# A change to a kernel

A Trainium2 kernel in Tile. Each change is traced through the code before it is run; then its result is given, and at the end why.

## The inputs

From the reference program:

~~~python
D_MODEL = 1024
BATCH = 1
SEQ = 512
DEPTH = 2
CHUNK = 64
Q_BLOCK = 128
ROPE_THETA = 10000.0
NORM_EPS = 1e-6
F32 = jnp.float32
SSM_HEAD_DIM = 64
SSM_HEADS = D_MODEL // SSM_HEAD_DIM
SSM_INNER = SSM_HEADS * SSM_HEAD_DIM
SSM_STATE = 128
SSM_GROUPS = 2
CONV_WIDTH = 4
SSM_CONV_CH = SSM_INNER + 2 * SSM_GROUPS * SSM_STATE
DIFF_HEAD_DIM = 64
DIFF_HEADS = D_MODEL // (2 * DIFF_HEAD_DIM)
DIFF_WIDTH = DIFF_HEADS * 2 * DIFF_HEAD_DIM
EVEN_SIZES = (SSM_INNER, SSM_CONV_CH, SSM_HEADS, DIFF_WIDTH, DIFF_WIDTH, DIFF_WIDTH)
EVEN_IN = SSM_INNER + SSM_CONV_CH + SSM_HEADS + 3 * DIFF_WIDTH
EVEN_MIX = SSM_INNER + DIFF_WIDTH
S5_WIDTH = D_MODEL // 2
S5_GROUP = 16
S5_GROUPS = S5_WIDTH // S5_GROUP
S5_STATE = 64
MLA_HEADS = 8
MLA_NOPE = 64
MLA_ROPE = 32
MLA_V = 64
MLA_Q_RANK = 384
MLA_KV_RANK = 256
MLA_WIDTH = MLA_HEADS * MLA_V
ODD_SIZES = (S5_WIDTH, MLA_Q_RANK, MLA_KV_RANK, MLA_ROPE)
ODD_IN = S5_WIDTH + MLA_Q_RANK + MLA_KV_RANK + MLA_ROPE
~~~

The reference program's inputs, by name, type and shape:

~~~text
x: float32 [1, 512, 1024]
positions: int32 [1, 512]
norm_mix: float32 [2, 1024]
ev_w_in: float32 [1, 1024, 5648]
ev_conv_w: float32 [1, 4, 1536]
ev_conv_b: float32 [1, 1536]
ev_dt_bias: float32 [1, 16]
ev_a_log: float32 [1, 16]
ev_d_skip: float32 [1, 16]
ev_gate_norm: float32 [1, 1024]
ev_lambdas: float32 [1, 4, 64]
ev_subln: float32 [1, 128]
ev_w_out: float32 [1, 2048, 1024]
od_w_in: float32 [1, 1024, 1184]
od_lam_re: float32 [1, 32, 64]
od_lam_im: float32 [1, 32, 64]
od_log_step: float32 [1, 32]
od_b_re: float32 [1, 32, 64, 16]
od_b_im: float32 [1, 32, 64, 16]
od_c_re: float32 [1, 32, 16, 64]
od_c_im: float32 [1, 32, 16, 64]
od_d_skip: float32 [1, 512]
od_w_glu: float32 [1, 512, 512]
od_b_glu: float32 [1, 512]
od_q_norm: float32 [1, 384]
od_w_uq: float32 [1, 384, 768]
od_kv_norm: float32 [1, 256]
od_w_ukv: float32 [1, 256, 1024]
od_w_out: float32 [1, 1024, 1024]
norm_ffn: float32 [2, 1024]
ffn_gate: float32 [2, 1024, 2816]
ffn_up: float32 [2, 1024, 2816]
ffn_down: float32 [2, 2816, 1024]
norm_final: float32 [1024]
~~~

## The kernel

This version passes the check below. Parts that the changes do not touch are left out, as marked.

~~~python
import math
from contextlib import ExitStack
import numpy as np
import concourse.bass as bass
import concourse.tile as tile
from concourse import mybir
from concourse._compat import with_exitstack
F32 = mybir.dt.float32
F32R = mybir.dt.float32r
BF16 = mybir.dt.bfloat16
I32 = mybir.dt.int32
AF = mybir.ActivationFunctionType
# ... lines 13 to 15 left out
P = 128
T = 512
# ... lines 18 to 98 left out
def _bc(ap, shape, axis):
    return ap.unsqueeze(axis).broadcast_to(shape)
class Trunk:
# ... lines 102 to 107 left out
    def pool(self, ctx, name, bufs=1, space=None):
# ... lines 109 to 119 left out
    def ps(self, tag):
        return self.t(self.pp[tag], [P, T], tag)
# ... lines 122 to 125 left out
        raw = self.t(self.wraw, [P, 2048], "raw")
# ... lines 127 to 129 left out
    def wsplit(self, raw, o, nk, cw, keep=None):
# ... lines 131 to 204 left out
        held, self.held = self.held, None
        for evac, ps in held:
            evac(ps)
    def drive(self, items):
        us = [x for x in items if isinstance(x, dict)]
        nxt = {id(u): v for u, v in zip(us, us[1:])}
        seen = set()
        for u in us:
            if u["keep"] is None or u["keep"] not in seen:
                self.left[u["key"]] = self.left.get(u["key"], 0) + 1
            seen.add(u["keep"])
        self.order = list(self.left)
        self.prep(us[0])
        for x in items:
            if isinstance(x, dict):
                if id(x) in nxt:
                    self.prep(nxt[id(x)])
                self.fetch()
                self.compute(x)
            else:
                x()
        self.flush()
# ... lines 227 to 272 left out
    def rstd_tm(self, acc, n, tag="rs", pre=None, scale=1.0):
# ... lines 274 to 288 left out
    def rstd_row(self, rtm, dst=None):
        nc = self.nc
        ps = self.sm_tile()
        for b in range(4):
            nc.tensor.matmul(ps[:, b * P:(b + 1) * P], lhsT=rtm[:, b:b + 1].broadcast_to([P, P]), rhs=self.ident,
# ... lines 294 to 326 left out
    def setup(self):
# ... lines 328 to 330 left out
        pad = self.pool(ctx, "pad")
        self.hp = self.pool(ctx, "hp")
        self.xnp = self.pool(ctx, "xnp")
        self.tmp = self.pool(ctx, "tmp")
        self.wraw = self.pool(ctx, "wraw", 2)
        self.whl = self.pool(ctx, "whl", 2)
        nc.gpsimd.memset(self.t(pad, [P, PAD], "pad")[:, 0:1], 0.0)
        self.pp = {n: self.pool(ctx, "ps_" + n, b, PSUM) for n, b in (("mm", 2), ("sc", 2), ("tp", 2), ("po", 2))}
        self.n_unit = 0
        self.raws, self.kept, self.left = {}, {}, {}
        self.queue, self.held = [], None
        self.cst_sb = self.t(cp, [P, NCST], "cst")
        self.par_sb = self.t(cp, [P, NPAR], "par")
        nc.scalar.dma_start(out=self.par_sb, in_=self.a["par"])
        nc.scalar.dma_start(out=self.cst_sb, in_=self.a["cst"])
        self.ident = self.cst("ident")
        self.ones = self.t(cp, [P, P], "ones")
        nc.gpsimd.memset(self.ones, 1.0)
        self.mrow = self.t(cp, [1, P], "mrow", BF16)
        nc.gpsimd.memset(self.mrow[:, 0:64], 1.0)
        nc.gpsimd.memset(self.mrow[:, 64:128], 0.0)
        self.nrow = self.t(cp, [1, 64], "nrow", BF16)
        nc.gpsimd.memset(self.nrow, NEG)
        self.rowb = self.t(cp, [P, 32], "rowb")
        nc.scalar.dma_start(out=self.rowb, in_=self.a["rowp"].broadcast_to([P, 32]))
        self.sel = self.t(cp, [64, 16], "sel", F32R)
        nc.scalar.copy(out=self.sel, in_=self.cst("sel")[0:64, :])
        self.halfpi = self.t(cp, [P, 1], "hpi")
        nc.gpsimd.memset(self.halfpi, math.pi / 2)
        self.h = [self.t(self.hp, [P, T], f"h{i}") for i in range(KD)]
        self.xn = [None] * KD
        nc.sync.dma_start(out=self.h[0], in_=self.a["xt"][0:P, :])
    def load_x(self):
        nc = self.nc
        for i in range(KD):
            if i:
                nc.sync.dma_start(out=self.h[i], in_=self.a["xt"][i * P:(i + 1) * P, :])
            if i == 3:
                self.raws["bc0"] = self.wload("bc0")
        for i in range(KD):
            self.xn[i] = self.split_x(self.xnp, f"x{i}", self.h[i], self.par("nm0", i))
    def first_squares(self, sq):
        nc = self.nc
        for i in range(KD):
            nc.scalar.activation(out=sq[i], in_=self.h[i], func=AF.Square)
            if i % 2:
                nc.vector.tensor_tensor(out=sq[i], in0=sq[i], in1=sq[i - 1], op=ALU.add)
                if i > 1:
                    nc.vector.tensor_tensor(out=sq[i], in0=sq[i], in1=sq[i - 2], op=ALU.add)
        return {"acc": sq[KD - 1]}
    @staticmethod
    def run(gen):
        for _ in gen:
            pass
    def turns(self, f, ang, tmp, w=T, pool=False):
        v = self.nc.vector
        e = self.nc.gpsimd if pool else v
        hi, lo, g, r = tmp
        v.tensor_copy(out=hi, in_=ang)
        hf = hi.bitcast(F32)
        e.tensor_tensor(out=lo, in0=ang, in1=hf, op=ALU.subtract)
        for n, (src, c) in enumerate(((hf, INV2PI[0]), (lo, INV2PI[0]), (hf, INV2PI[1]))):
            yield
            v.tensor_scalar(out=g, in0=src, scalar1=c, scalar2=None, op0=ALU.mult)
            v.tensor_scalar(out=r, in0=g, scalar1=MAGIC, scalar2=MAGIC, op0=ALU.add, op1=ALU.subtract)
            if n == 0:
                e.tensor_tensor(out=f, in0=g, in1=r, op=ALU.subtract)
            else:
                e.tensor_tensor(out=g, in0=g, in1=r, op=ALU.subtract)
                e.tensor_tensor(out=f, in0=f, in1=g, op=ALU.add)
        yield
        v.scalar_tensor_tensor(out=f, in0=lo, scalar=INV2PI[1], in1=f, op0=ALU.mult, op1=ALU.add)
        v.scalar_tensor_tensor(out=f, in0=ang, scalar=INV2PI[2], in1=f, op0=ALU.mult, op1=ALU.add)
        self.wrap(f, r, pool)
    def wrap(self, f, r, pool=False):
        v = self.nc.vector
        e = self.nc.gpsimd if pool else v
        v.tensor_scalar(out=r, in0=f, scalar1=MAGIC, scalar2=MAGIC, op0=ALU.add, op1=ALU.subtract)
        e.tensor_tensor(out=f, in0=f, in1=r, op=ALU.subtract)
        v.tensor_scalar(out=f, in0=f, scalar1=-0.4999999, scalar2=0.4999999, op0=ALU.max, op1=ALU.min)
# ... lines 411 to 419 stand in the diff
        self.sincos(cos, cos, sin, sg, tmp[1])
    def sincos(self, f, cos, sin, sg, tmp):
        nc = self.nc
        nc.scalar.activation(out=sin, in_=f, func=AF.Sin, scale=sg)
        nc.scalar.activation(out=tmp, in_=f, func=AF.Abs)
        nc.scalar.activation(out=cos, in_=tmp, func=AF.Sin, bias=self.halfpi, scale=-2.0 * math.pi)
    def even(self, E):
        nc, a = self.nc, self.a
        V, A, G, PE = nc.vector, nc.scalar, nc.gpsimd, nc.tensor
        ident = self.ident
        xs8 = lambda: self.xn
        ctx = ExitStack()
        sp = ssp = None
        def t2(tag, dt=F32, bufs=None):
            return self.t(sp, [P, T], tag, dt, bufs)
        def sm(tag, w=64, dt=F32, bufs=None):
            return self.t(ssp, [P, w], "s_" + tag, dt, bufs)
        def start():
            nonlocal sp, ssp
            sp, ssp = self.pool(ctx, "ev"), self.pool(ctx, "evs")
            self.load_x()
            self.held = []
        def first_norm():
            E["st"] = self.first_squares([t2(x) for x in ("hs00", "hs01", "hs02", "hs10", "hs11", "hs12", "fx0",
                                                          "fx1")])
            E["mask"] = sm("mask", P)
            nc.sync.dma_start(out=E["mask"], in_=a["mask"])
            self.norm_done(E)
            self.rope = {n: self.t(self.cp, [P, T], "rope_" + n) for n in ("cos", "sin")}
            tq = [t2("qa0", F32R if i == 2 else F32, 2) for i in range(2)]
            tq += [t2("qa1", F32R if i == 0 else F32, 2) for i in range(2)] + [t2("eb1")]
            E["rope"] = self.rope_tables(self.rope["cos"], self.rope["sin"], self.cst("if64"), self.cst("sg64"), tq, True)
        def rope_step():
            next(E["rope"], None)
        def ropes():
            for n in ("cos", "sin"):
                V.tensor_tensor(out=self.rope[n], in0=self.rope[n], in1=E["rbc"], op=ALU.mult)
        def raw_tile():
            return self.t(ssp, [P, T + 4], "qraw", bufs=2)
        def lam():
            lp = sm("lp", 2)
            V.memset(lp, 0.0)
            lam4 = self.par("lam", 0, 4)
            V.tensor_tensor(out=lp[0:64, :], in0=lam4[0:64, 0:4:2], in1=lam4[0:64, 1:4:2], op=ALU.mult)
            psl = self.sm_tile()
            PE.matmul(psl[:, 0:2], lhsT=self.ones, rhs=lp, start=True, stop=True)
            le = sm("le", 2)
            A.activation(out=le, in_=psl[:, 0:2], func=AF.Exp)
            E["nlam"] = sm("nlam", 1)
            V.scalar_tensor_tensor(out=E["nlam"], in0=le[:, 1:2], scalar=-LAM_INIT, in1=le[:, 0:1], op0=ALU.add,
                                   op1=ALU.subtract)
        def ev_dt(_, ps):
            E["dt16"] = t2("eb0")[0:16, :]
            A.copy(out=E["dt16"], in_=ps[:16, :])
            self.later(1, steps1)
            self.later(5, steps2)
            self.later(6, steps3)
        def steps1():
            psd = self.sm_tile()
            for b in range(4):
                PE.transpose(psd[:, b * 16:(b + 1) * 16], E["dt16"][:, b * P:(b + 1) * P], ident[0:16, 0:16])
            xv = sm("xv")
            for b in range(4):
                V.scalar_tensor_tensor(out=xv[:, b * 16:(b + 1) * 16], in0=psd[:, b * 16:(b + 1) * 16],
                                       scalar=E["rtm"][:, b:b + 1], in1=self.rowb[:, 0:16], op0=ALU.mult,
                                       op1=ALU.add)
            e, w, z, z2, pl = (sm(n) for n in ("e", "w", "z", "z2", "pl"))
            V.scalar_tensor_tensor(out=w, in0=xv, scalar=-1.0, in1=xv, op0=ALU.mult, op1=ALU.min)
            A.activation(out=e, in_=w, func=AF.Exp)
            V.tensor_scalar(out=w, in0=e, scalar1=2.0, scalar2=None, op0=ALU.add)
            V.reciprocal(out=w, in_=w)
            V.tensor_tensor(out=z, in0=e, in1=w, op=ALU.mult)
            V.tensor_tensor(out=z2, in0=z, in1=z, op=ALU.mult)
            V.tensor_scalar(out=pl, in0=z2, scalar1=2.0 / 17, scalar2=2.0 / 15, op0=ALU.mult, op1=ALU.add)
            for c in (13, 11, 9, 7, 5, 3, 1):
                V.tensor_tensor(out=pl, in0=pl, in1=z2, op=ALU.mult)
                V.tensor_scalar(out=pl, in0=pl, scalar1=2.0 / c, scalar2=None, op0=ALU.add)
            V.tensor_tensor(out=pl, in0=pl, in1=z, op=ALU.mult)
            dtm = E["dtm"] = sm("dtm")
            V.scalar_tensor_tensor(out=dtm, in0=xv, scalar=0.0, in1=pl, op0=ALU.max, op1=ALU.add)
# ... lines 500 to 583 left out
        def head_decay(h, eb):
            ps = self.ps("sc")
            PE.matmul(ps, lhsT=self.sel[:, h:h + 1].broadcast_to([64, P]), rhs=E["acsr"], start=True, stop=True)
# ... lines 587 to 601 left out
        def pair_out(i, eb, ms):
# ... lines 603 to 607 left out
            for c in range(4):
                for hh in range(2):
                    co = ((2 * i + hh) % 8) * 64
                    PE.matmul(py[hh * 64:hh * 64 + 64, c * P:(c + 1) * P], lhsT=xdt[g][c][:, co:co + 64],
                              rhs=ms[hh][:, c * P:(c + 1) * P], start=True, stop=True)
# ... lines 613 to 640 left out
        W = {}
# ... lines 642 to 645 left out
                    ps = self.ps("mm" if p or half else "sc")
# ... lines 647 to 711 left out
        def scores(hd, qb):
            (qa, q2), (k1, k2) = qs[hd], ks[hd]
            if qb == 3:
                W["ss", hd] = sm("ss", 8, bufs=2)
            ss = W["ss", hd]
            n = (qb + 1) * P
            qsl = slice(qb * P, (qb + 1) * P)
            nm = sm("nmx", 2, bufs=2)
            pp = W["pp", hd, qb] = [t2(((("md1", "xs7"), ("hs12", "pp1")) if hd > 2 else (("md1", "fx0"), ("fx1", "pp1")))[c][qb % 2])
                                    for c in range(2)]
            for c in range(2):
# ... lines 723 to 726 left out
                A.activation(out=pp[c][:, :n], in_=ps[:, :n], func=AF.Exp, bias=nm[:, c:c + 1],
                             accum_out=ss[:, 2 * qb + c:2 * qb + c + 1])
            rr = sm("rr", 1, bufs=2)
            V.reciprocal(out=rr, in_=ss[:, 2 * qb + 1:2 * qb + 2])
            V.scalar_tensor_tensor(out=rr, in0=ss[:, 2 * qb:2 * qb + 1], scalar=E["nlam"], in1=rr, op0=ALU.mult,
                                   op1=ALU.mult)
            V.scalar_tensor_tensor(out=pp[0][:, :n], in0=pp[1][:, :n], scalar=rr, in1=pp[0][:, :n], op0=ALU.mult,
                                   op1=ALU.add)
        def flip(hd, qb):
            n = (qb + 1) * P
            pp = W["pp", hd, qb]
            tp = self.sm_tile()
            for kb in range(qb + 1):
                PE.transpose(tp[:, kb * P:(kb + 1) * P], pp[0][:, kb * P:(kb + 1) * P], ident)
            pt = W["pt", hd, qb] = t2(("eb1", "hs11")[qb % 2])
            A.copy(out=pt[:, :n], in_=tp[:, :n])
        def attend(hd, qb):
            if qb == 3:
                W["po", hd] = self.ps("po")
                W["sq", hd] = sm("sq", 4, bufs=2)
            po, s2, pt = W["po", hd], W["sq", hd], W["pt", hd, qb]
            qsl = slice(qb * P, (qb + 1) * P)
            for kb in range(qb + 1):
                o = (kb % 2) * 256 + (hd % 2) * P
                PE.matmul(po[:, qsl], lhsT=pt[:, kb * P:(kb + 1) * P], rhs=vt[hd - hd % 2 + kb // 2][:, o:o + P],
                          start=kb == 0, stop=kb == qb)
            junk = sm("junk", P)
            A.activation(out=junk[:, 0:P], in_=po[:, qsl], func=AF.Square, accum_out=s2[:, qb:qb + 1])
            if qb > 0:
                return
            ss = W["ss", hd]
# ... lines 758 to 766 left out
            o = W["o", hd] = t2("eb0")
            V.tensor_tensor(out=o.rearrange("p (b d) -> p b d", b=4), in0=po.rearrange("p (b d) -> p b d", b=4),
                            in1=_bc(fac, [P, 4, P], 2), op=ALU.mult)
        def attend_end(hd):
            o = W["o", hd]
# ... lines 772 to 794 left out
        items = [start] + self.units("dt", 1, xs8, ev_dt, tags=mt) + [first_norm]
        items += self.units("bc", 4, xs8, ev_xbc, 1, tags=mt, j0=8)
        rs = rope_step
        items += ux[:2] + [L(bc_work, 0), rs] + ux[2:3] + [rs] + ux[3:4] + [L(bc_work, 1), rs]
        items += ux[4:5] + [rs, mask_rows] + self.weave(ux[5:], [L(make_xdt, 0, 0), rs] + [L(make_xdt, 0, c) for c in (1, 2, 3)])
# ... lines 800 to 807 left out
        for hd in range(8):
            for qb in (3, 2, 1, 0):
                steps.append((hd, qb))
# ... lines 811 to 858 left out
        items, j0 = [], 0
# ... lines 860 to 893 left out
            ps = self.ps("mm")
# ... lines 895 to 922 left out
    def finish(self, hf):
# ... lines 924 to 932 left out
        r = self.rsqrt_small(ms, 2, "rs")
# ... lines 934 to 961 left out
    def s5_prep(self, sp, tp):
# ... lines 963 to 966 left out
        raw = self.t(tp, [P, 4, 16, 16], "bcraw")
# ... lines 968 to 1032 left out
        S["tt"], S["rc"], S["rs"] = [None] * 4, [None] * 4, [None] * 4
# ... lines 1034 to 1053 left out
        for Q in range(4):
            q0 = 4 * Q
            e = [self.t(tp, [P, 4, 4, 32], f"p_e{ri}") for ri in range(2)]
            cx = [self.t(sp, [P, 4, 5, 32], f"cx{ri}{Q}") for ri in range(2)]
            for x in e + cx:
                V.memset(x, 0.0)
            yield from expand(e, lambda j: co[:, 0, j, q0:q0 + 4], lambda j: co[:, 1, j, q0:q0 + 4], 4,
                   [raw[:, 0, q0:q0 + 4, :], raw[:, 1, q0:q0 + 4, :]], False)
            yield
            yield from expand(cx, lambda j: pw[:, 0, j, q0:q0 + 4], lambda j: pw[:, 1, j, q0:q0 + 4], 5,
                   [raw[:, 2, q0:q0 + 4, :], raw[:, 3, q0:q0 + 4, :]], True)
            yield
            for ri in range(2):
                ps = self.sm_tile()
                for q in range(4):
                    PE.transpose(ps[:, q * P:(q + 1) * P], e[ri][:, q].rearrange("p i c -> p (i c)"), self.ident)
                S["b"][ri][Q] = self.t(sp, [P, T], f"b{ri}{Q}")
                A.copy(out=S["b"][ri][Q], in_=ps)
                S["cx"][ri][Q] = cx[ri]
            pk = self.sm_tile()
            for ri in range(2):
                for q in range(4):
                    PE.matmul(pk[32 * q:32 * q + 32, 0:P], lhsT=e[ri][:, q, 3, :],
                              rhs=cx[ri][:, q, 0:4, :].rearrange("p j c -> p (j c)"), start=ri == 0, stop=ri == 1)
            tt = S["tt"][Q] = self.t(sp, [P, 4, P], f"tt{Q}")
            G.memset(tt, 0.0)
            for i in range(4):
                for q in range(4):
                    A.copy(out=tt[32 * i:32 * i + 32, q, 32 * i:P], in_=pk[32 * q:32 * q + 32, 0:P - 32 * i])
            yield
            c_, s_ = self.t(sp, [P, 4, P], f"rc{Q}"), self.t(sp, [P, 4, P], f"rs{Q}")
            ci = _bc(cidx, [P, 4, P], 1)
            V.tensor_tensor(out=s_, in0=_bc(f4h.bitcast(F32)[:, q0:q0 + 4], [P, 4, P], 2), in1=ci, op=ALU.mult)
            V.tensor_scalar(out=c_, in0=s_, scalar1=MAGIC, scalar2=MAGIC, op0=ALU.add, op1=ALU.subtract)
            V.tensor_tensor(out=s_, in0=s_, in1=c_, op=ALU.subtract)
            V.tensor_tensor(out=c_, in0=_bc(f4l[:, q0:q0 + 4], [P, 4, P], 2), in1=ci, op=ALU.mult)
            V.tensor_tensor(out=c_, in0=c_, in1=s_, op=ALU.add)
            self.wrap(c_, s_)
            yield
            rt = self.t(tp, [P, 4, P], "p_rt")
            A.activation(out=s_, in_=c_, func=AF.Sin, scale=2.0 * math.pi)
            A.activation(out=rt, in_=c_, func=AF.Abs)
            A.activation(out=c_, in_=rt, func=AF.Sin, bias=self.halfpi, scale=-2.0 * math.pi)
            S["rc"][Q], S["rs"][Q] = c_, s_
            yield
        self.rope = {n: self.t(self.cp, [P, T], "rope_" + n) for n in ("cos", "sin")}
        b4 = raw.rearrange("p a q h -> p (a q h)")
        tq = [x.rearrange("p a b c -> p (a b c)") for x in e]
        tq += [self.t(tp, [P, 4, P], "p_rt", F32R).rearrange("p a b -> p (a b)"), b4[:, 0:T], b4[:, T:2 * T]]
        yield from self.rope_tables(self.rope["cos"], self.rope["sin"], self.cst("if32"), self.cst("sg32"), tq)
    def odd(self, E):
        nc, a = self.nc, self.a
        V, A, G, PE = nc.vector, nc.scalar, nc.gpsimd, nc.tensor
        ident = self.ident
        xs8 = lambda: self.xn
        ctx = ExitStack()
        sp = None
        def start():
            nonlocal sp
            sp = self.pool(ctx, "od")
            self.dram = self.pool(ctx, "swap", space=bass.MemoryType.DRAM)
            self.norm_done(E)
        def t2(tag, dt=F32, bufs=None, shape=None):
            return self.t(sp, shape or [P, T], tag, dt, bufs)
        def t5(tag, dt=F32):
            return self.t(E["s5p"], [P, T], tag, dt)
        u4, yf = [None] * 4, [None] * 4
        def ev_u(Q, ps):
            us = t2("us", bufs=2)
            V.tensor_tensor(out=us.rearrange("p (i c) -> p i c", i=4), in0=ps.rearrange("p (c i) -> p i c", i=4),
                            in1=E["rbc"].rearrange("p (c i) -> p i c", i=4), op=ALU.mult)
            u4[Q] = t2(f"u4{Q}", shape=[P, 4, P])
            self.regroup(u4[Q], us)
        def v4(x):
            return x.rearrange("p (q c) -> p q c", q=4)[:, :, 0:P - 1]
        def s5a(Q):
            S = self.s5
            pb = [self.ps("po") for _ in range(2)]
            for ri in range(2):
                for q in range(4):
                    PE.matmul(pb[ri][:, q * P:(q + 1) * P], lhsT=S["b"][ri][Q][:, q * P:(q + 1) * P],
                              rhs=u4[Q][:, q, :], start=True, stop=True)
# ... lines 1136 to 1142 stand in the diff
            V.tensor_tensor(out=t[1], in0=pb[1], in1=s_, op=ALU.mult)
            V.tensor_tensor(out=t[2], in0=pb[1], in1=c_, op=ALU.mult)
            V.tensor_tensor(out=t[3], in0=pb[0], in1=s_, op=ALU.mult)
            self.padd(t[0], t[0], t[1])
            self.padd(t[2], t[2], t[3], ALU.subtract)
            yield
            for q in range(4):
                for x in (t[0], t[2]):
                    V.tensor_tensor_scan(x[:, q * P:(q + 1) * P],
                                         S["r4"][:, 4 * Q + q:4 * Q + q + 1].broadcast_to([P, P]),
                                         x[:, q * P:(q + 1) * P], 0.0, op0=ALU.mult, op1=ALU.add)
            yield
            if Q == 1:
                hr, hi = (t5(f"b{ri}0").rearrange("p (q c) -> p q c", q=4) for ri in range(2))
            elif Q == 3:
                hr, hi = (t2(f"t{ri}", shape=[P, 4, P]) for ri in range(2))
            else:
                hr, hi = t2("hr", shape=[P, 4, P]), t2("hi", shape=[P, 4, P])
            G.memset(hr[:, :, 0:1], 0.0)
            G.memset(hi[:, :, 0:1], 0.0)
            V.tensor_tensor(out=hr[:, :, 1:P], in0=v4(t[0]), in1=v4(c_), op=ALU.mult)
            G.tensor_tensor(out=v4(t[1]), in0=v4(t[2]), in1=v4(s_), op=ALU.mult)
            V.tensor_tensor(out=hi[:, :, 1:P], in0=v4(t[2]), in1=v4(c_), op=ALU.mult)
            G.tensor_tensor(out=v4(t[3]), in0=v4(t[0]), in1=v4(s_), op=ALU.mult)
            V.tensor_tensor(out=hr[:, :, 1:P], in0=hr[:, :, 1:P], in1=v4(t[1]), op=ALU.subtract)
            G.tensor_tensor(out=hi[:, :, 1:P], in0=hi[:, :, 1:P], in1=v4(t[3]), op=ALU.add)
            yield
            ps = self.ps("sc")
            for q in range(4):
                o = ps[:, q * P:(q + 1) * P]
                PE.matmul(o, lhsT=S["tt"][Q][:, q, :], rhs=u4[Q][:, q, :], start=True, stop=False)
                PE.matmul(o, lhsT=S["cx"][0][Q][:, q, 1:5, :].rearrange("p j c -> p (j c)"), rhs=hr[:, q, :],
                          start=False, stop=False)
                PE.matmul(o, lhsT=S["cx"][1][Q][:, q, 1:5, :].rearrange("p j c -> p (j c)"), rhs=hi[:, q, :],
                          start=False, stop=True)
            yy = t2("us", bufs=2)
            for q in range(4):
                sl = slice(q * P, (q + 1) * P)
                V.scalar_tensor_tensor(out=yy[:, sl], in0=u4[Q][:, q, :], scalar=self.par("d4", 4 * Q + q),
                                       in1=ps[:, sl], op0=ALU.mult, op1=ALU.add)
            A.activation(out=yy, in_=yy, func=AF.Gelu_apprx_tanh)
            yf[Q] = t2(f"yf{Q}")
            self.regroup(yf[Q].rearrange("p (j c) -> p j c", j=4), yy)
        cq, ck = [None] * 3, [None] * 2
        sq_, sk_ = {"acc": None}, {"acc": None}
        def ev_c(lst, tag, st_, gain):
            def f_(j, ps):
                lst[j] = self.split_x(sp, f"{tag}{j}", ps, self.par(gain, j))
                if tag == "cq":
                    self.stat_add(st_, ps, sp, "scq")
                else:
                    self.stat_add(st_, ps)
            return f_
        def rot(raw, n, dst):
            sw = t2("hi")
            V.stream_shuffle(out=sw[0:n], in_=raw[0:n], mask=[(k + 16) % 32 for k in range(32)])
            G.tensor_tensor(out=dst, in0=raw[0:n], in1=self.rope["cos"][0:n], op=ALU.mult)
            V.tensor_tensor(out=sw[0:n], in0=sw[0:n], in1=self.rope["sin"][0:n], op=ALU.mult)
            G.tensor_tensor(out=dst, in0=dst, in1=sw[0:n], op=ALU.add)
        def ev_kr(_, ps):
            x = t2("us", bufs=2)[0:32, :]
            V.tensor_tensor(out=x, in0=ps[0:32, :], in1=E["rbc"][0:32, :], op=ALU.mult)
            E["krot"] = t5("cx10")[0:32, :]
            rot(x, 32, E["krot"])
        def rows_k():
            E["rk"] = self.rstd_tm(sk_["acc"], 256, "rk", E["rtm"])
        def rows_k2():
            E["rkb"] = self.rstd_row(E["rk"], self.t(self.stp, [P, T], "sacc"))
        def rows_q():
            E["rq"] = self.rstd_tm(sq_["acc"], 384, "rq", E["rtm"], 96.0 ** -0.5)
        def rows_q2():
            E["rqb"] = self.rstd_row(E["rq"], t2("scq"))
        vt = [None] * 4
        def values(hi, lo):
            for b in range(4):
                ps = self.ps("sc")
                bs = slice(b * P, (b + 1) * P)
                for k in range(2):
                    PE.matmul(ps, lhsT=ck[k][0][:, bs], rhs=hi[:, k, :], start=k == 0, stop=False)
                    PE.matmul(ps, lhsT=ck[k][1][:, bs], rhs=hi[:, k, :], start=False, stop=False)
                    PE.matmul(ps, lhsT=ck[k][0][:, bs], rhs=lo[:, k, :], start=False, stop=k == 1)
                vt[b] = t5(f"b0{b}")
                A.activation(out=vt[b], in_=ps, func=AF.Identity, scale=E["rk"][:, b:b + 1])
        qr, qk = [None, None], [None] * 4
        def ev_qr(half):
            def f_(ps):
                x = t2("us", bufs=2)
                V.tensor_tensor(out=x, in0=ps, in1=E["rqb"], op=ALU.mult)
                qr[half] = t5(f"tt{2 + half}")
                rot(x, P, qr[half])
            return f_
        def ev_qk(m, n):
            def f_(ps):
# ... lines 1236 to 1242 stand in the diff
                    x = qk[m - 2][n]
                qk[m][n] = x
                for hh in range(2):
                    rw = slice(64 * hh, 64 * hh + 64)
                    V.tensor_tensor(out=x[hh][0:64, :], in0=ps[rw, :], in1=E[("rqb", "rkb")[n]][rw, :], op=ALU.mult)
                    h4 = (2 * m + hh) % 4
                    src = qr[m // 2][32 * h4:32 * h4 + 32, :] if n == 0 else E["krot"]
                    A.copy(out=x[hh][64:96, :], in_=src)
            return f_
        yd = [None] * 4
        W = {}
# ... lines 1254 to 1260 stand in the diff
                          rhs=qk[m][1][hh][0:100, :n], start=True, stop=True)
                V.tensor_reduce(out=nm[:, hh:hh + 1], in_=ps[:, :n], axis=AX.X, op=ALU.max, negate=True)
                A.activation(out=pp[hh][:, :n], in_=ps[:, :n], func=AF.Exp, bias=nm[:, hh:hh + 1],
                             accum_out=ss[:, hh:hh + 1])
            V.reciprocal(out=rr, in_=ss)
            V.tensor_scalar(out=pp[0][:, :n], in0=pp[0][:, :n], scalar1=rr[:, 0:1], scalar2=None, op0=ALU.mult)
            A.mul(out=pp[1][:, :n], in_=pp[1][:, :n], mul=rr[:, 1:2])
        def flip(m, qb):
            n = (qb + 1) * P
            pp = W["pp", m, qb]
            pt = W["pt", m, qb] = [t5(f"tt{hh}") if qb % 2 else t2(f"u4{hh}") for hh in range(2)]
            for hh in range(2):
                tp = self.sm_tile()
                for kb in range(qb + 1):
                    PE.transpose(tp[:, kb * P:(kb + 1) * P], pp[hh][:, kb * P:(kb + 1) * P], ident)
                (A.copy if hh else V.tensor_copy)(out=pt[hh][:, :n], in_=tp[:, :n])
        def attend(m, qb):
            if qb == 3:
                W["po", m] = self.ps("po")
            po, pt = W["po", m], W["pt", m, qb]
            for kb in range(qb + 1):
                for hh in range(2):
                    h = 2 * m + hh
                    PE.matmul(po[64 * hh:64 * hh + 64, qb * P:(qb + 1) * P], lhsT=vt[kb][:, 64 * h:64 * h + 64],
                              rhs=pt[hh][:, kb * P:(kb + 1) * P], start=kb == 0, stop=kb == qb)
            if qb:
                return
            hi, lo = (t5(f"cx{n}{3 - m}", F32R) for n in range(2))
            A.copy(out=hi, in_=po)
            V.tensor_tensor(out=lo, in0=po, in1=hi.bitcast(F32), op=ALU.subtract)
            yd[m] = (hi, lo)
        yh, yc = [None] * 4, [None] * 4
        def y_split(Q):
            yh[Q] = self.split_x(self.xnp, f"x{Q}", yf[Q], None)
        def ev_glu(j, ps):
            sg = t2("us", bufs=2)
            A.activation(out=sg, in_=ps, func=AF.Sigmoid, bias=self.par("bglu", j))
            V.tensor_tensor(out=sg, in0=sg, in1=yf[j], op=ALU.mult)
            hi, lo = t2(f"t{j}", F32R), t2(("hr", "hi", "u42", "u43")[j], F32R)
            perm = sg.rearrange("p (i c) -> p c i", i=4)
            hv, lv = (x.rearrange("p (c i) -> p c i", i=4) for x in (hi, lo))
            A.copy(out=hv, in_=perm)
            V.tensor_tensor(out=lv, in0=perm, in1=hv.bitcast(F32), op=ALU.subtract)
            yc[j] = (hi, lo)
        def ev_oc(j, ps):
            V.tensor_tensor(out=self.h[j], in0=self.h[j], in1=ps, op=ALU.add)
        st2 = E["st2"] = {"acc": None}
        def ev_od(j, ps):
            V.tensor_tensor(out=self.h[j], in0=self.h[j], in1=ps, op=ALU.add)
            self.norm_in(j, st2, "nf1")
        L = lambda f, *x: (lambda *y: f(*x, *y))
        mt = ("mm", "sc")
        uu = self.units("u", 4, xs8, ev_u, tags=mt)
        uck = self.units("ck", 2, xs8, ev_c(ck, "ck", sk_, "kn"))
        ec = ev_c(cq, "cq", sq_, "qn")
        ucq = self.units("cq", 2, xs8, ec) + [self.unit("cr", 0, xs8, L(ec, 2))]
        ukr = [self.unit("cr", 1, xs8, L(ev_kr, 0))]
        lq, lk = lambda: cq, lambda: ck
        def uqr(half):
            return self.unit(("vq", "qn0")[half], (1, 4)[half], lq, ev_qr(half))
        def uqk(m):
            return [self.unit(f"qn{m - m % 2}", 2 * (m % 2) + n, (lq, lk)[n], ev_qk(m, n)) for n in range(2)]
        uv = self.unit("vq", 0, None, None, body=values)
        gens = {}
        def s5(*Qs):
            def f_():
                for Q in Qs:
                    if Q not in gens:
                        gens[Q] = s5a(Q)
                    next(gens[Q], None)
            return f_
        items = [start] + uu[:3] + [s5(0), uu[3], s5(0), uck[0], s5(1, 0), uck[1], lambda: self.later(2, rows_k, rows_k2),
                                    s5(1), ucq[0], s5(1), s5(0), ucq[1], s5(2), ucq[2], s5(2, 1),
                                    lambda: self.later(1, rows_q)]
        qk0, qk1 = uqk(0), uqk(1)
        items += ukr + [s5(3, 2), uv, s5(3, 2), qk0[1], qk1[1], rows_q2, uqr(0), s5(3), qk0[0], s5(3), qk1[0], uqr(1)]
        steps = [(m, qb) for m in range(4) for qb in (3, 2, 1, 0)]
        def stage(n):
            def f_():
                if n % 2 == 0 and 0 <= n - 4 < 16:
                    attend(*steps[n - 4])
                    attend(*steps[n - 3])
                if 0 <= n - 2 < 16:
                    flip(*steps[n - 2])
                if n < 16:
                    scores(*steps[n])
            return f_
        ug = self.units("gl", 4, lambda: yh, ev_glu, 4)
        uc = self.units("yc", 8, lambda: yc, ev_oc, 4)
        at = [stage(n) for n in range(19)]
        items += [L(y_split, Q) for Q in range(4)] + ug + at[:4]
        items += self.weave(uqk(2), at[4:8])
        items += self.weave(uc[:3] + uqk(3), at[8:12])
        items += self.weave(uc[3:], at[12:])
        items += self.units("yd", 8, lambda: yd, ev_od, 4)
        items += [self.flush, ctx.close]
        return items
@with_exitstack
def tile_trunk(ctx, tc, a, out):
    k = Trunk(ctx, tc, a, out)
    k.setup()
    E0, E1, E2, E3 = {}, {}, {}, {}
    c2, c3, c4 = ExitStack(), ExitStack(), ExitStack()
    def open_s5():
        E2["s5p"] = k.pool(c2, "s5")
        E2["prep"] = k.s5_prep(E2["s5p"], k.pool(c3, "s5t"))
        E1["st"] = E0["st2"]
    def back():
        next(E2["prep"], None)
    def close_s5t():
        for _ in E2["prep"]:
            pass
        c3.close()
        E2["st"] = E1["st2"]
    def open_fin():
        c2.close()
        k.finp = k.pool(c4, "fin")
        k.otm = k.t(k.finp, [P, 4, D], "otm")
        E3["st"] = E2["st2"]
# ... lines 1380 to 1386 stand in the diff
def pack(i):
    i = {k: np.asarray(v) for k, v in i.items()}
    f = np.float32
    par = np.zeros((P, NPAR), f)
    def put(n, v):
        o, w = PAR[n]
        par[:v.shape[0], o:o + w] = v
    put("nm0", _cols(i["norm_mix"][0]))
    put("nm1", _cols(i["norm_mix"][1]))
    put("nf0", _cols(i["norm_ffn"][0]))
    put("nf1", _cols(i["norm_ffn"][1]))
    put("nfin", _cols(i["norm_final"]))
    put("gn", _cols(i["ev_gate_norm"][0]))
    put("cw", _cols(i["ev_conv_w"][0]))
    put("cb", _cols(i["ev_conv_b"][0]))
    put("dsk", _cols(np.repeat(i["ev_d_skip"][0], 64)))
    put("sub", _cols(i["ev_subln"][0]))
    put("lam", i["ev_lambdas"][0].T)
    put("qn", _cols(i["od_q_norm"][0]))
    put("kn", _cols(i["od_kv_norm"][0]))
    put("bglu", _cols(i["od_b_glu"][0]))
    put("lre", _cols(i["od_lam_re"][0]))
    put("lim", _cols(i["od_lam_im"][0]))
    put("lst", _cols(np.repeat(i["od_log_step"][0], 64)))
    put("d4", np.tile(i["od_d_skip"][0].reshape(16, 32).T, (4, 1)))
    cst = np.zeros((P, NCST), f)
    def putc(n, v):
        o, w = CST[n]
        cst[:, o:o + w] = v
    r = np.arange(P)
    putc("ident", np.eye(P))
    mask = (r[:, None] <= r[None, :]).astype(f)
    cidx = np.ascontiguousarray(np.broadcast_to(r[None, :], (P, P))).astype(f)
    if64 = (10000.0 ** (-np.arange(32) * (2.0 / 64))).astype(f)
    if32 = (10000.0 ** (-np.arange(16) * (2.0 / 32))).astype(f)
    putc("if64", if64[r % 32][:, None])
    putc("if32", if32[r % 16][:, None])
    tp = f(2.0 * math.pi)
    putc("sg64", np.where(r % 64 < 32, -tp, tp)[:, None])
    putc("sg32", np.where(r % 32 < 16, -tp, tp)[:, None])
    cm = np.zeros((8, T), f)
    for b in range(4):
        cm[b, P * b:P * b + 64] = 1.0
        cm[4 + b, P * b + 64:P * b + P] = NEG
    putc("sel", (r[:, None] % 32 == np.arange(16)[None, :]) & (r[:, None] < 64))
    rowp = np.concatenate([i["ev_dt_bias"][0], i["ev_a_log"][0]])[None, :]
    bc = np.concatenate([_t16(i["od_b_re"][0]), _t16(i["od_b_im"][0]),
                         _t16(i["od_c_re"][0].transpose(0, 2, 1)), _t16(i["od_c_im"][0].transpose(0, 2, 1))], axis=1)
    arrays = {"xt": i["x"][0].T, "positions": i["positions"], "par": par, "cst": cst, "mask": mask, "cidx": cidx,
              "rowp": rowp, "s5bc": bc, "cmask": cm}
    mats = {n: i[n][0] for n in ("ev_w_in", "ev_w_out", "od_w_in", "od_w_glu", "od_w_uq", "od_w_ukv", "od_w_out")}
    for n in ("ffn_gate", "ffn_up", "ffn_down"):
        mats[n + "0"], mats[n + "1"] = i[n]
    flat = {}
    for f_, parts in CHUNKS.values():
        flat.setdefault(f_, []).append(np.concatenate(
            [mats[n][k0 * P:(k0 + nk) * P, cc].reshape(nk, P, -1).transpose(1, 0, 2).reshape(P, -1)
             for n, k0, nk, cc in parts], axis=1).ravel())
    for f_, v in flat.items():
        arrays[f_] = np.concatenate(v)
    return {k: np.ascontiguousarray(v) for k, v in arrays.items()}
def _t16(v):
    return v.reshape(16, P, 16).transpose(1, 0, 2).reshape(P, 256)
def kernel(**inputs):
    import concourse.bacc as _bacc
    import concourse.tile as _tile
    from concourse.bass_utils import run_bass_kernel_spmd as _run
    arrays = pack(inputs)
    nc = _bacc.Bacc("TRN2", target_bir_lowering=False, num_devices=1, dynamic_dma_scratch_size=1024)
    aps, feed = {}, {}
    for n, v in arrays.items():
        feed[f"in_{n}_dram"] = v
        aps[n] = nc.dram_tensor(f"in_{n}_dram", v.shape, mybir.dt.from_np(v.dtype), kind="ExternalInput").ap()
    out = nc.dram_tensor("out_0_dram", (T, D), F32, kind="ExternalOutput").ap()
    with _tile.TileContext(nc) as tc:
        tile_trunk(tc, aps, out)
    r = _run(nc, [feed], core_ids=[0])
    return r.results[0]["out_0_dram"].reshape(1, T, D)
~~~

## The check

Each version is built for the chip and then run in the instruction-level simulator with its race detector on. The run must end, and the outputs must be finite and agree with the reference within bounds. A version can fail by a data race, a semaphore race, a deadlock, NaN or inf, wrong values, a read of memory that it has not written, or a refusal by the build. The simulator fills memory that was never written with NaN and refuses most reads of bytes that still belong to an earlier tile. Tile gives a tile its slot at its first write; tiles of one tag take their slots in the order in which the code first writes them, while other ready work may be reordered; a deadlock over slots is found when the kernel is built. The race detector takes semaphore waits and drains, with what follows from them, as order. Queue order serves between TensorE's matmuls and transposes, except in the row-tile case below; on another engine it does not order a compute instruction's write after an earlier compute instruction's read, whatever the distance. It also counts as data races, when nothing orders them, two engines on one PSUM bank and 32-partition quadrant, reads included; two matmuls from different row tiles of one tiling mode into one bank and quadrant; and two Pool instructions in which different Q7 cores both read or both write the same 16 partitions, the cores being counted from each operand's start partition. A wait on an engine's compute instruction covers its earlier compute instructions. Most reads of SBUF or PSUM bytes last written under another tensor's name are refused, padding included.

## Change 1, to the kernel above

~~~diff
--- before.py
+++ after.py
@@ -411,9 +411,9 @@
     def rope_tables(self, cos, sin, invf, sg, tmp, pool=False):
         nc = self.nc
         posi = tmp[0].bitcast(I32)
-        self.tc.keep_in_program_order(nc.scalar.dma_start(out=posi, in_=self.a["positions"].broadcast_to([P, T])))
+        nc.scalar.dma_start(out=posi, in_=self.a["positions"].broadcast_to([P, T]))
         ang = tmp[1]
-        self.tc.keep_in_program_order(nc.vector.tensor_copy(out=ang, in_=posi))
+        nc.vector.tensor_copy(out=ang, in_=posi)
         nc.vector.tensor_scalar(out=ang, in0=ang, scalar1=invf, scalar2=None, op0=ALU.mult)
         yield from self.turns(cos, ang, tmp[2:5] + [tmp[0]], T, pool)
         yield
@@ -1136,7 +1136,7 @@
             c_, s_ = (S[n][Q].rearrange("p q c -> p (q c)") for n in ("rc", "rs"))
             t = [t2(x, F32R if Q == 1 else F32) if Q < 3 else t5(x)
                  for x in (("t0", "t1", "t2", "t3"), ("cq1h", "cq1l", "cq2h", "cq2l"), ("t0", "t1", "t2", "t3"),
-                           ("rc0", "rs0", "rc1", "rs1"))[Q]]
+                           ("tt0", "rs0", "tt1", "rs1"))[Q]]
             if Q == 1:
                 t = [x.bitcast(F32) for x in t]
             V.tensor_tensor(out=t[0], in0=pb[0], in1=c_, op=ALU.mult)
@@ -1236,7 +1236,8 @@
                 if qk[m] is None:
                     qk[m] = [None, None]
                 if m < 2:
-                    x = [t5(f"{('b1', 'rc')[n]}{2 * (m % 2) + hh}") for hh in range(2)]
+                    x = [t5((("b10", "b11"), ("rc0", "rc1"), ("b12", "b13"), ("rc2", "rs2"))[2 * m + n][hh])
+                         for hh in range(2)]
                     for hh in range(2):
                         A.dma_start(out=x[hh][96:100, :], in_=a["cmask"][4 * n:4 * n + 4, :])
                 else:
@@ -1254,7 +1255,7 @@
         def scores(m, qb):
             n = (qb + 1) * P
             nm, ss, rr = (self.t(self.stp, [P, 2], x, bufs=2) for x in ("nmx", "ssum", "rsum"))
-            pp = W["pp", m, qb] = [t5(f"rs{2 * (qb % 2) + hh}") for hh in range(2)]
+            pp = W["pp", m, qb] = [t5((("rs0", "rs1"), ("rc3", "rs3"))[qb % 2][hh]) for hh in range(2)]
             for hh in range(2):
                 ps = self.ps("sc")
                 PE.matmul(ps[:, :n], lhsT=qk[m][0][hh][0:100, qb * P:(qb + 1) * P],
@@ -1380,7 +1381,8 @@
     items = k.even(E0) + [open_s5] + k.ffn(0, E1, "nm1", back) + [close_s5t]
     items += k.odd(E2) + [open_fin] + k.ffn(1, E3, "nfin")
     k.fin = [[], []]
-    k.drive(items)
+    with tc.manual_schedule(engines={mybir.EngineType.DVE}):
+        k.drive(items)
     c4.close()
 def _cols(v):
     return np.ascontiguousarray(np.asarray(v).reshape(-1, P).T)
~~~

### Trace

1. The diff, hunk by hunk.
 - `rope_tables`: drops `keep_in_program_order` around the positions DMA (ACT queue) and the DVE copy. The DMA still writes `tmp[0]`, and the copy still reads it and writes `tmp[1]`.
 - `s5a`, Q == 3: `t` moves from tags rc0, rs0, rc1, rs1 to tt0, rs0, tt1, rs1 of pool "s5".
 - `ev_qk`: (m,n) = (0,0) b10,b11; (0,1) rc0,rc1; (1,0) b12,b13; (1,1) rc2,rs2. The last was rc2,rc3.
 - `scores` in `odd`: `pp` is rs0,rs1 for even qb and rc3,rs3 for odd qb. The odd case was rs2,rs3.
 - `tile_trunk`: `k.drive(items)` runs under `manual_schedule` for DVE.

2. Positions DMA. Does the copy still follow it? `ang` is written from `posi`, the same tile the DMA writes, so Tile tracks a read after write and adds the wait. In `even`, `tmp[0]` and `tmp[1]` are the two "qa0" buffers. The first is first-written by the DMA, the second by the copy that depends on it, so the order within the tag holds. In `s5_prep`, `tmp[0]` is `e[0]`, last read by the transposes and the `pk` matmuls of Q 3, a tracked write after read. `tmp[0]` returns as `r` in `turns`, written after the copy has read it on the same tile. The dropped calls leave no access without an edge.

3. What DVE order adds. If a DVE instruction first-writes a new tile of a single-slot tag while a reader of the old tile stands later in the code and is on DVE, or depends on a later DVE instruction, the two wait for each other. Free scheduling could have hidden such a case. Each renamed tag needs that test.

4. The generator steps in `odd`. Each `s5a` has four parts: products, scans, hr/hi, output.
 - Q0 runs in `s5(0)`, `s5(0)`, `s5(1,0)`, and the `s5(0)` before ucq[1].
 - Q1 runs in `s5(1,0)`, `s5(1)`, `s5(1)`, `s5(2,1)`.
 - Q2 runs in `s5(2)`, `s5(2,1)`, `s5(3,2)`, `s5(3,2)`.
 - Q3 runs in `s5(3,2)`, `s5(3,2)`, `s5(3)`, `s5(3)`.

5. Q3's new `t`. tt0's old tile is last read by PE in Q0 part 4. tt1's is last read in Q1 part 4, inside `s5(2,1)`. Both stand before the first `s5(3,2)`. rs0 and rs1 are last read in part 3 of Q0 and Q1, also earlier. The old tiles are [P,4,P] and the new ones [P,T], both 2048 bytes per partition in fp32. Each of the four products writes its whole tile, so the scans and `v4` read only written bytes.

6. Is Q3's `t` still live when another tile takes its tag? Parts 1 to 3 use it, and part 3 is the `s5(3)` after uqr(0). Between them stand uv (b00 to b03), qk0[1] (rc0, rc1), qk1[1] (rc2, rs2) and uqr(0) (tt2). None is tt0, rs0, tt1 or rs1. With the old names, qk0[1] would have taken rc0 and rc1 while part 3 on DVE came later, a cycle under fixed DVE order. The rename removes that one.

7. The `ev_qk` tiles.
 - rc0, rc1: `S["rc"]` last read in Q1 part 3. Clear.
 - rc2, rs2: last read in Q2 part 3, in the first `s5(3,2)`, before qk1[1]. Clear.
 - b10: the `S["b"]` tile, then Q1's `hi`, read by PE in `s5(2,1)`; qk0[0] comes later. b11 is read in Q1 part 1.
 - b12, b13: read in part 1 of Q2 and Q3; qk1[0] comes after both.
 Index 2*m+n spans 0 to 3 for m < 2, and m >= 2 reuses `qk[m - 2][n]` without indexing the tuple. Rows 0:64, 64:96 and 96:100 are written and `scores` reads 0:100.

8. Could `pp` overwrite a live operand? `qk` lives to the last scores in b10 to b13, rc0 to rc2 and rs2. `pp` uses rs0, rs1, rc3, rs3: disjoint. rc3 and rs3 are last read as `c_` and `s_` in Q3 part 3, before any stage. `stage(n)` calls `flip(n-2)` before `scores(n)`, which has the same parity, so for n = 2 the readers of step 0's `pp` (rc3, rs3) are already in the code. At n = 15, flip(13) precedes scores(15). At n = 18 only the attends remain.

9. `pt` on tt0 and tt1. These tags now also held Q3's `t`, dead since part 3. At n = 3, flip(1) (qb 2) writes u40/u41, last read as `u4` in part 4 of Q0 and Q1. At n = 2, flip(0) (qb 3) writes tt0/tt1. At n = 4, attend(0) and attend(1) precede flip(2), which takes tt again. At n = 5, flip(3) follows attend(1). No cycle.

10. Unrenamed tags of `odd` under DVE order. `rot` takes "hi" in `ev_kr`, by DVE `stream_shuffle`. If the evacuation runs in its own unit, before the first `s5(3,2)`, Q0's hi is already read and Q2's comes after. `compute` is left out, so its timing is not printed. Were it delayed into uv, the old hi's PE readers in Q2 part 4 would still follow DVE work of part 3 already issued; the printed lines show no cycle. uqr(0)'s hi follows Q2 part 4, and uqr(1)'s tt3 follows Q3 part 4. Q1's cq1h to cq2l end in part 3, before ucq[1]. Q3's hr/hi on t0 and t1 follow Q2 part 3. krot on cx10 follows Q0 part 4, and is read for the last time in uqk(3), before attend(3,0) takes cx10.

11. `even` and `s5_prep` under the same order. ss and sq have two buffers, with readers in `attend(hd, 0)`; `nmx` and `rr` are used at once. p_e0 and p_e1 of one Q are read by PE before the next Q's memset. `rope_cos` and `rope_sin` get their second tiles in `s5_prep`, after `even` has been traced. The md1/xs7/fx tags, the stage order in `even`, and the weight splits are left out and cannot be closed here.

12. Engine rules and races. No new operand type, partition start or PSUM tile appears; the Pool operands keep their partitions. The Trainium skill, in its VectorE page, says the DRAIN does not protect a same-engine read after write, but Tile still generates the waits, and fixed order removes none. Space: no new tag is introduced in "s5", and every tag keeps 2048 bytes.

13. Weighing. The riskiest access is Q3's `t` against the DVE-ordered `ev_qk` writes; it is closed by `"tt0", "rs0", "tt1", "rs1"` together with the `rc2`, `rs2` entry. The residual risk is a slot cycle in the unprinted parts of `even`, the ffn or the splits, which would appear as a deadlock at the build. The forecast is a pass.

Verdict before the run: it passes the check (chance of passing: 77 in 100).

### Result

The version passed the check.

## Why change 1 passed

A near version deadlocked:

~~~text
DeadlockException: Deadlock detected!
Tile rc3_1588_8420 (needed by I-8422, InstDMACopy from kernel.py::1241) is waiting for a slot of tag 'rc3' of pool 's5' (bufs=1); all of that tag's slots are held by rc3_1417_7546.
Tile mm_1601_8470 (needed by I-8471, InstMatmult from kernel.py::145) is waiting for a slot of tag 'mm' of pool 'ps_mm' (bufs=2); all of that tag's slots are held by mm_1586_8412, mm_1593_8438.
Tile whi_1608_8514 (needed by I-8516, InstTensorCopy from kernel.py::137) is waiting for a slot of tag 'whi' of pool 'whl' (bufs=2); all of that tag's slots are held by whi_1591_8434, whi_1599_8466.
[cut]
~~~

From that version to this one:

~~~diff
--- before.py
+++ after.py
@@ -1237,5 +1237,6 @@
                     qk[m] = [None, None]
                 if m < 2:
-                    x = [t5(f"{('b1', 'rc')[n]}{2 * (m % 2) + hh}") for hh in range(2)]
+                    x = [t5((("b10", "b11"), ("rc0", "rc1"), ("b12", "b13"), ("rc2", "rs2"))[2 * m + n][hh])
+                         for hh in range(2)]
                     for hh in range(2):
                         A.dma_start(out=x[hh][96:100, :], in_=a["cmask"][4 * n:4 * n + 4, :])
@@ -1255,5 +1256,5 @@
             n = (qb + 1) * P
             nm, ss, rr = (self.t(self.stp, [P, 2], x, bufs=2) for x in ("nmx", "ssum", "rsum"))
-            pp = W["pp", m, qb] = [t5(f"rs{2 * (qb % 2) + hh}") for hh in range(2)]
+            pp = W["pp", m, qb] = [t5((("rs0", "rs1"), ("rc3", "rs3"))[qb % 2][hh]) for hh in range(2)]
             for hh in range(2):
                 ps = self.ps("sc")
~~~

The riskiest place is a tag taken before the last DVE read of its old tile. Under `manual_schedule`, DVE follows code order. The items run `qk0[1], qk1[1], rows_q2, uqr(0), s5(3)`, and Q3's part 3, which reads `v4(c_)` from its rc3 tile, is that `s5(3)`.

The near version's entry for m = 1, n = 1 gave rc2 and rc3. Its message names rc3 wanted by the DMA of `ev_qk` and held by an earlier rc3 tile; in the printed lines the only earlier rc3 tile is `S["rc"][3]`. The new tile's evacuation, `V.tensor_tensor(out=x[hh][0:64, :]`, stands on DVE ahead of the reads that would free the slot, which closes a cycle. The mm and whi lines are likely the backlog.

Here the entry is `("rc2", "rs2")`. Both old tiles are last read in Q2's part 3, in the first `s5(3,2)`, before `qk1[1]`. Since rs2 then holds a live key, `pp` moves to `("rc3", "rs3")`, free once Q3's part 3 is done, before any stage.

`"tt0", "rs0", "tt1", "rs1"` likewise keeps Q3's `t` off rc0 and rc1, which `qk0[1]` takes. The original kernel used the old names safely because its DVE order was not fixed.

The one-slot rule comes from the message; the fixed DVE order is read from the name and argument of `manual_schedule`, and the deadlock agrees with it.

On a chip. No chip run of this version is shown, and a pass in the simulator leaves that open.

The trace in hindsight. Steps 4, 7 and 8 decided it: the generator parts, rc2 and rs2 free before `qk1[1]`, and rc3 and rs3 free before any stage. Step 6 worked the same cycle for rc0 and rc1; that variant is not run. The rc3 cycle of the near version was never written out, though step 13 credits the `rc2`, `rs2` entry.

Step 12 is false in "every tag keeps 2048 bytes": the cx tags hold [P, 4, 5, 32] in fp32, 2560 bytes per partition. The renamed tags do hold 2048, so nothing follows from it.

Step 10 left the timing of `compute` open, and step 11 the unprinted tags of `even` and the splits. The pass settles both, and step 13's residual slot cycle, for this build.

To carry over. When an engine is put in fixed program order, check for each single-slot tag that, after that engine's write to the new tile, the code has no reader of the old tile that is on that engine or depends on a later instruction of it, counting generator steps by hand. After moving one tile to another tag, recheck the tag it displaced.
